# A change to a kernel

A Trainium2 kernel in Tile for eight cores. Each change is traced through the code before it is run; then its result is given, and at the end why.

## The inputs

From the reference program:

~~~python
D_MODEL = 2048
BATCH = 1
SEQ = 256
DEPTH = 2
GRID_W = 64
CTX_LEN = 256
HEAD_DIM = 128
BLOCK = 128
ROPE_THETA = 10000.0
EPS = 1e-6
NEG_INF = -1e30
A_HEADS = 8
A_KV_HEADS = 2
A_GROUP = A_HEADS // A_KV_HEADS
WINDOW = 128
A_WIDTH = A_HEADS * HEAD_DIM
A_KV = A_KV_HEADS * HEAD_DIM
B_WIDTH = 1024
HYENA_ORDER = 2
HYENA_BANDS = 16
HYENA_EMB = 1 + 2 * HYENA_BANDS
HYENA_HID = 64
SHORT_CONV = 3
DECAY_TARGET = 1e-2
DECAY_MAX = abs(math.log(DECAY_TARGET)) / 0.3
DECAY_MIN = abs(math.log(DECAY_TARGET)) / 1.5
C_HEADS = 8
C_KV_HEADS = 2
C_GROUP = C_HEADS // C_KV_HEADS
C_WIDTH = C_HEADS * HEAD_DIM
C_KV = C_KV_HEADS * HEAD_DIM
M_HEADS = 8
Q_LORA = 512
KV_LORA = 256
NOPE_DIM = 128
ROPE_DIM = 64
V_DIM = 128
QK_DIM = NOPE_DIM + ROPE_DIM
M_WIDTH = M_HEADS * V_DIM
BRANCH = A_WIDTH + B_WIDTH
EVEN_SPLIT = (A_WIDTH, A_KV, A_KV, 3 * B_WIDTH, BRANCH)
ODD_SPLIT = (C_WIDTH, C_KV, C_KV, Q_LORA, KV_LORA, ROPE_DIM, BRANCH)
EVEN_IN = sum(EVEN_SPLIT)
~~~

The reference program's inputs, by name, type and shape, before any split over the cores:

~~~text
x: bfloat16 [1, 256, 2048]
c: bfloat16 [1, 2048]
ctx: bfloat16 [1, 256, 2048]
c_ctx: bfloat16 [2048]
ada_w: bfloat16 [2, 2048, 6144]
ada_b: bfloat16 [2, 6144]
norm_g: bfloat16 [2, 2048]
w_out: bfloat16 [2, 2048, 2048]
ev_w_in: bfloat16 [1, 2048, 6656]
ev_qn_g: bfloat16 [1, 128]
ev_kn_g: bfloat16 [1, 128]
ev_sink: bfloat16 [1, 8]
ev_conv_w: bfloat16 [1, 3, 3072]
ev_conv_b: bfloat16 [1, 3072]
hy_w1: bfloat16 [1, 33, 64]
hy_b1: bfloat16 [1, 64]
hy_f1: bfloat16 [1, 64]
hy_w2: bfloat16 [1, 64, 64]
hy_b2: bfloat16 [1, 64]
hy_f2: bfloat16 [1, 64]
hy_w3: bfloat16 [1, 64, 4096]
hy_bias: bfloat16 [1, 2, 1024]
od_w_in: bfloat16 [1, 2048, 4416]
od_qn_g: bfloat16 [1, 128]
od_kn_g: bfloat16 [1, 128]
od_cq_g: bfloat16 [1, 512]
od_ckv_g: bfloat16 [1, 256]
od_wuq: bfloat16 [1, 512, 1536]
od_wukv: bfloat16 [1, 256, 2048]
od_mq_g: bfloat16 [1, 192]
od_mk_g: bfloat16 [1, 192]
~~~

## The kernel

This version passes the check below. Parts that the changes do not touch are left out, as marked.

~~~python
import math
import numpy as np
import ml_dtypes
import concourse.bass as bass
from concourse import mybir
BF = mybir.dt.bfloat16
F32 = mybir.dt.float32
FR = mybir.dt.float32r
ALU = mybir.AluOpType
ACT = mybir.ActivationFunctionType
AX = mybir.AxisListType
CB = ("core_a", "core_b", "hbm")
# ... lines 13 to 22 left out
def _tables():
# ... lines 24 to 38 left out
    def perm(n):
# ... lines 40 to 44 left out
        return p.T.copy()
# ... lines 46 to 72 left out
    t["ident"] = np.eye(128, dtype=np.float32)
    return t
def kernel(tc, ins, outs):
    nc = tc.nc
    V, S, P, T, DQ = nc.vector, nc.scalar, nc.gpsimd, nc.tensor, nc.sync
# ... lines 78 to 82 left out
    with es:
        cp = es.enter_context(tc.sbuf_pool(name="cp", bufs=1))
        wp = es.enter_context(tc.sbuf_pool(name="wp", bufs=1))
# ... lines 86 to 94 left out
        up = es.enter_context(tc.psum_pool(name="up", bufs=1))
        mp = es.enter_context(tc.psum_pool(name="mp", bufs=2))
        def acc(shape=(128, 512), dt=F32):
            return accp.tile(list(shape), dt, name="acc", tag="acc")
        def misc(shape=(128, 512), dt=F32):
            return mp.tile(list(shape), dt, name="misc", tag="misc")
        def mm(out, lhsT, rhs, start, stop):
            T.matmul(out, lhsT, rhs, start=start, stop=stop)
        def warm(n):
            pw = misc()
            for i in range(n):
                mm(pw[:], wo0[0][:, 0, 0:128], wo0[0][:, 0:2, :].rearrange("p a n -> p (a n)"), True, True)
        def tmp(shape, dt, tag, bufs=None):
# ... lines 108 to 149 left out
        S.dma_start(out=hw2[:], in_=ins["hy_w2"][0])
        zf = tmp((33, 256), F32, "zf")
        S.dma_start(out=zf[:], in_=tabs["zfeat"][:, :])
        hw1 = tmp((33, 64), BF, "hw1")
        S.dma_start(out=hw1[:], in_=ins["hy_w1"][0])
# ... lines 155 to 157 left out
        ident = cp.tile([128, 128], F32, name="ident")
        DQ.dma_start(out=ident[:], in_=tabs["ident"][:, :])
# ... lines 160 to 222 left out
        U0 = {(c, hl): wp.tile([128, 8, 512], BF, name=f"U0{c}{hl}", tag="u0" + "abcd"[2 * c + hl]) for c in range(2) for hl in range(2)}
# ... lines 224 to 229 left out
        def w0tail():
# ... lines 231 to 250 left out
            for i in (1, 0):
                if i == 0:
                    DQ.dma_start(out=w1r[:], in_=wod[:, :, 2048:2368])
                    DQ.dma_start(out=wuq[:], in_=ins["od_wuq"][0].rearrange("(k p) n -> p k n", p=128))
                    DQ.dma_start(out=wukv[:], in_=ins["od_wukv"][0].rearrange("(k p) n -> p k n", p=128))
# ... lines 256 to 266 left out
        wukv = wp.tile([128, 2, 256], BF, name="wukv")
# ... lines 268 to 286 left out
        def rows_bc(r, n=4, out=None):
            pb = out if out is not None else misc((128, 512))
            for i in range(n):
# ... lines 290 to 292 left out
                V.scalar_tensor_tensor(dl[:], identb[:], r[:, i:i + 1], dh[:], op0=ALU.mult, op1=ALU.subtract)
# ... lines 294 to 296 left out
        V.tensor_copy(identb[:], ident[:])
        pc = misc((128, 32), BF)
# ... lines 299 to 303 left out
        V.tensor_tensor(scb[:, 1].rearrange("p s k -> p (s k)"), cs[:], scb[:, 0].rearrange("p s k -> p (s k)"), op=ALU.subtract)
        xown = cp.tile([128, 2, 512], BF, name="xown")
        pxo = misc((128, 2, 512), BF)
# ... lines 307 to 310 left out
        pvh = misc((128, 20), BF)
# ... lines 312 to 316 left out
        pa01 = acc((128, 2, 2, 2))
# ... lines 318 to 323 left out
        def ada_mm(l, part, pa=None):
            pa = misc((128, 2, 2, 2)) if pa is None else pa
# ... lines 326 to 344 left out
        def sin_layer(ps, bi, fi):
# ... lines 346 to 349 left out
            V.tensor_scalar(n[:], n[:], MAGIC, None, op0=ALU.subtract)
# ... lines 351 to 362 left out
        def warm0(n):
            pw = misc()
# ... lines 365 to 379 left out
        p1 = misc((64, 256))
        mm(p1[:], hw1f[:], zf[:], True, True)
        warm0(1)
        prb = acc()
# ... lines 384 to 387 left out
        for i in range(4):
            V.tensor_scalar(dhl[:, 0, i, :], identb[:], rst[:, i:i + 1], None, op0=ALU.mult)
            if i == 0:
                V.tensor_tensor(rl0[:], rst[:], rh0[:], op=ALU.subtract)
# ... lines 392 to 398 left out
        pa00 = acc((128, 2, 2, 2))
# ... lines 400 to 407 left out
        for c in range(2):
# ... lines 409 to 413 left out
            for s in range(2):
                sl = slice(s * 256, s * 256 + 256)
                V.scalar_tensor_tensor(us[c, 1][:, sl], xa[:, c, sl], adar[0, 0][:, c, s:s + 1], us[c, 0][:, sl], op0=ALU.add, op1=ALU.subtract)
# ... lines 417 to 428 left out
        pz, px1, px2, pgb = acc(), acc(), acc(), acc()
        piece(pz, "z", 0)
        p2 = misc((64, 256))
# ... lines 432 to 436 left out
        V.tensor_tensor(h2h[:, 1, :], h2[:], h2h[:, 0, :], op=ALU.subtract)
# ... lines 438 to 442 left out
        for c in range(2):
            ph = misc((128, 4, 128))
# ... lines 445 to 452 left out
            V.tensor_tensor(sd[:, c, 1], hd[:, :, 0, :], hd[:, :, 1, :], op=ALU.subtract)
        piece(px1, "x1", 2)
        pn = misc((128, 2, 2, 128))
# ... lines 456 to 458 left out
        S.copy(hn[:], pn[:])
# ... lines 460 to 464 left out
        pvb = misc((128, 32), BF)
# ... lines 466 to 485 left out
        pny = misc((128, 2, 128))
# ... lines 487 to 495 left out
        S.copy(KD[:], KA[:])
        V.tensor_tensor(KD[0:1, 0], pny[0:1], hin[0:1], op=ALU.mult)
        next_phase("p2")
        def lc_tr(zt):
            pzt = misc((128, 2, 2, 128))
            for c in range(2):
                for s in range(2):
                    T.transpose(pzt[:, c, s, :], zt[:, s, c * 128:(c + 1) * 128], ident[:])
            zT = tmp((128, 2, 256), FR, "zT")
            S.copy(zT[:], pzt[:].rearrange("p c s n -> p c (s n)"))
            return zT
        def lc_dft(zT, order):
# ... lines 508 to 517 left out
            V.tensor_tensor(Y[:, 0:2], m1[:], m2[:], op=ALU.subtract)
# ... lines 519 to 524 left out
        def lc_inv(Y, zt, order, xm, zname):
            py = misc((128, 2, 256))
# ... lines 527 to 533 left out
        def tokss(ps, n, d, r_name, its=2):
            sq = tmp((128, 512), FR, "sq")
            S.activation(sq[0:d, 0:n], ps, ACT.Square)
            pss = misc((128, 4, 2))
# ... lines 538 to 552 left out
        def rope(o, n, tab, pm, d=128):
            pr = misc((128, 512))
# ... lines 555 to 560 left out
        def split(dst, src):
            S.copy(dst[0], src)
            V.tensor_tensor(dst[1], src, dst[0], op=ALU.subtract)
# ... lines 564 to 586 left out
        pkk = acc((128, 128))
        pvo = acc((128, 128))
# ... lines 589 to 598 left out
        S.copy(kvs[:, 256:384], pvo[:])
# ... lines 600 to 609 left out
        pssk = misc((128, 2))
# ... lines 611 to 613 left out
        pq = acc()
# ... lines 615 to 617 left out
        prk = rows_bc(rk, 1, out=acc())
# ... lines 619 to 638 left out
        qsc = cp.tile([128, 4], F32, name="qsc")
        V.tensor_scalar(qsc[:, 0:1], vec("eq"), 128 ** -0.5, None, op0=ALU.mult)
        V.tensor_scalar(qsc[:, 1:2], vec("oq"), 128 ** -0.5, None, op0=ALU.mult)
        V.tensor_scalar(qsc[:, 2:3], vec("mqn"), 192 ** -0.5, None, op0=ALU.mult)
        V.tensor_scalar(qsc[:, 3:4], vec("mqr"), 192 ** -0.5, None, op0=ALU.mult)
# ... lines 644 to 646 left out
        qn = gained(pq[:], qsc[:, 0:1], 512)
        sqq = tmp((128, 512), FR, "sq")
        S.activation(sqq[:], pq[:], ACT.Square)
        pga = acc()
# ... lines 651 to 658 left out
        S.copy(qhl[:, 0, :], qn[:])
        for h in range(2):
            V.tensor_copy(khl[:, h, :].rearrange("p (r t) -> p r t", r=4), KVG0[:, ds(kvh * 4, 4), h * 128:(h + 1) * 128])
        V.tensor_tensor(qhl[:, 1, :], qn[:], qhl[:, 0, :], op=ALU.subtract)
        P.tensor_copy(v0[:], KVG0[:, ds(kvh * 4, 4), 256:384])
        pssq = misc((128, 4, 2))
# ... lines 665 to 697 left out
        def av(e, dg, nk, oT, q0, vch):
            pp = misc((128, 512))
# ... lines 700 to 708 left out
        def score0(qt):
            lat = qt < 2
            nk, k0 = (512, 0) if lat else (256, 256)
            ps = up.tile([128, 512], F32, name="ps", tag=f"u{qt % 2}") if qt != 2 else acc()
# ... lines 713 to 724 left out
        pys = [acc((128, 2, 256)), acc((128, 2, 256))]
# ... lines 726 to 729 left out
        def pT0_of(qt):
            e, zs = ez[qt]
            n = NK0[qt] // 128
            pp = misc((128, 512))
# ... lines 734 to 736 left out
            (S.copy if qt % 2 else V.tensor_copy)(pT[:, 0:n * 128], pp[:, 0:n * 128])
# ... lines 738 to 746 left out
        po = [None, acc()]
# ... lines 748 to 790 left out
        V.tensor_tensor(b1[:, :, 1, :], adar[1, 0][:], b1[:, :, 0, :], op=ALU.subtract)
# ... lines 792 to 802 left out
        w1a.append(wp.tile([128, 4, 1024], BF, name="w1a2", tag="ob0"))
# ... lines 804 to 827 left out
        UG = [wp.tile([128, 8, 512], BF, name=f"UG{i}", tag="u0" + "ca"[i]) for i in range(2)]
# ... lines 829 to 837 left out
        for s in range(2):
            for c in range(2):
                V.scalar_tensor_tensor(ha[:, c, SL[s]], pys[s][:, c, :], gA[:, c, s:s + 1], xA[:, c, SL[s]], op0=ALU.mult, op1=ALU.add)
            for c in range(2):
                src = ha[:, c, SL[s]].rearrange("p (S t) -> p S t", S=8)
                S.copy(ut[:, :, c, 0, s, :], src)
                V.tensor_tensor(ut[:, :, c, 1, s, :], src, ut[:, :, c, 0, s, :], op=ALU.subtract)
# ... lines 845 to 849 left out
        pw = misc()
# ... lines 851 to 865 left out
        pss = misc((128, 4, 2))
# ... lines 867 to 873 left out
        for c in range(2):
            S.copy(ul[0][:, c, :].rearrange("p (S t) -> p S t", S=8), ut[:, :, c, 0, 0, :])
# ... lines 876 to 896 left out
        pmkv, pmq = acc((128, 2, 64)), acc((128, 4, 32))
# ... lines 898 to 906 left out
        for q_ in range(2):
            V.tensor_tensor(down[:, q_, :], ident[:, ds(tb * 32, 32)], rst1[:, ds(2 * q_ + kvh, 1)].to_broadcast([128, 32]), op=ALU.mult)
# ... lines 909 to 914 left out
        def bc_f32(pb, r, n, p=128, w=128):
            for i in range(n):
                d = tmp((128, 128), F32, "bcd", 6)
                if i % 2 == 0:
                    S.activation(d[0:p, 0:w], ident[0:p, 0:w], ACT.Copy, scale=r[:, i:i + 1])
                else:
                    V.tensor_scalar(d[0:p, 0:w], ident[0:p, 0:w], r[:, i:i + 1], None, op0=ALU.mult)
# ... lines 922 to 952 left out
        pk1 = acc((128, 2, 64))
# ... lines 954 to 958 left out
        psa = misc((64, 2, 2))
# ... lines 960 to 962 left out
        pmr = acc((128, 64))
# ... lines 964 to 981 left out
        pba = misc((128, 96))
        bc_f32(pba, ra, 1, 64, 64)
        da = tmp((64, 32), F32, "da")
        V.tensor_scalar(da[0:32, :], ident[0:32, 0:32], ra[0:32, 1:2], None, op0=ALU.mult)
# ... lines 986 to 989 left out
        psb = misc((64, 3, 2))
# ... lines 991 to 997 left out
        S.copy(mkv_v[:, :, 0, :], tmkv[:])
        V.tensor_tensor(tmq[:], tmqg[:], pba[:, 64:96].unsqueeze(1).to_broadcast([128, 4, 32]), op=ALU.mult)
        S.copy(mq_v[:, :, 0, :], tmq[:])
# ... lines 1001 to 1005 left out
        for i in range(2):
            S.activation(dr[i][:], ident[:], ACT.Copy, scale=rst1[:, i:i + 1])
# ... lines 1008 to 1011 left out
        def fill_a():
            yield V.tensor_tensor(mkv_v[:, :, 1, :], tmkv[:], mkv_v[:, :, 0, :], op=ALU.subtract)
            yield V.tensor_tensor(mq_v[:, :, 1, :], tmq[:], mq_v[:, :, 0, :], op=ALU.subtract)
# ... lines 1015 to 1023 left out
        pq1 = acc()
# ... lines 1025 to 1032 left out
        phr = misc((128, 2, 256))
        for a in range(2):
            for c in range(2):
                T.transpose(phr[:, a, c * 128:(c + 1) * 128], hs[:, c, a * 128:(a + 1) * 128], ident[:])
        pbb = misc((128, 3, 64))
        bc_f32(pbb[:].rearrange("p a t -> p (a t)"), rbb, 3, 64, 64)
        S.copy(h1r[:], phr[:])
        V.scalar_tensor_tensor(tk[:], tk[:], vec("ok"), pbb[:, 0:2, :], op0=ALU.mult, op1=ALU.mult)
        V.scalar_tensor_tensor(tmr[0:64], tmr[0:64], vec("mkr", 0, 64), pbb[0:64, 2:3, :], op0=ALU.mult, op1=ALU.mult)
        tl = tmp((128, 2, 32), F32, "tl")
        V.tensor_copy(tl[:], tk[:, :, 0:32])
        q1mm(4)
        pa12_mm(1)
        prk1 = misc((128, 3, 32))
        mm(prk1[:, 0:2, :], perm[:], tl[:], True, True)
        mm(prk1[0:64, 2, :], perm64[:], tmr[0:64, 0, 0:32], True, True)
        V.tensor_tensor(tk[:, :, 0:32], tl[:], r128o[:, 0:1, :].to_broadcast([128, 2, 32]), op=ALU.mult)
        rm = tmp((128, 2, 32), F32, "rm")
        rm2 = tmp((64, 2, 32), F32, "rm2")
        V.tensor_tensor(rm2[:, 1, :], tmr[0:64, 0, 0:32], r64o[:, 0, :], op=ALU.mult)
        ada_post(1, 2, pa12)
        gd = tmp((128, 2, 128), F32, "rdiag", 1)
        for c in range(2):
            S.activation(gd[:, c, :], ones_m[:], ACT.Copy, scale=adar[1, 2][:, c, 0:1])
        V.tensor_tensor(rm[:], prk1[:, 0:2, :], r128o[:, 1:2, :].to_broadcast([128, 2, 32]), op=ALU.mult)
        V.tensor_tensor(rm2[:, 0, :], prk1[0:64, 2, :], r64o[:, 1, :], op=ALU.mult)
        V.tensor_tensor(tk[:, :, 0:32], tk[:, :, 0:32], rm[:], op=ALU.add)
        V.tensor_tensor(tmr[0:64, 0, 0:32], rm2[:, 0, :], rm2[:, 1, :], op=ALU.add)
        split((ks_v[:, :, 0, :], ks_v[:, :, 1, :]), tk[:])
        split((mkr_v[0:64, 0, :], mkr_v[0:64, 1, :]), tmr[0:64, 0, :])
        cc.remote_dma_broadcast_einops(KVb[:], KSb[:], remote_sem=cc.sems[1], repeat="R p f -> S p R f")
        for i, d in enumerate((KVa[:], KVb[:])):
            cc.wait_inc(cc.sems[i], 16, acquire=[d])
        cctx.__exit__(None, None, None)
        V.tensor_copy(w1g[1][0:1, 0, 0:2], KSb[0:1, 0:2])
        load_w1g(1)
        load_wo1(0)
        load_wo1(1)
        def mqg(a, h):
            o = 256 + 64 * a + 32 * h
            return KVa[:, :, o:o + 32]
        def mkvg(a, h):
            o = 128 * a + 64 * h
            return KVa[:, :, o:o + 64]
        def krg(h):
            return KVb[0:64, :, 384 + 64 * h:448 + 64 * h]
        pg1 = [None, None]
        def gproj(h, k0, k1_):
            if k0 == 0:
                pg1[h] = acc()
                bias_mm(pg1[h][:, 256:260], lambda k: w1g[h][:, k, :], 128)
            for k in range(k0, k1_):
                mm(pg1[h][:, 0:256], w1g[h][:, k, :], ugr(k, 0), k == 0, k == 15)
        gb1 = tmp((128, 3, 2), F32, "gb1")
        pkn = acc()
        for a in range(2):
            for h in range(2):
                mm(pkn[:], wukv[:, a, 0:128], mkvg(a, h), a == 0 and h == 0, a == 1 and h == 1)
        pqn = up.tile([128, 512], F32, name="pqn", tag="u0")
        for a in range(4):
            for h in range(2):
                mm(pqn[:, 0:256], wuq[:, a, 0:128], mqg(a, h), a == 0 and h == 0, a == 3 and h == 1)
        pqr = up.tile([128, 512], F32, name="pqr", tag="u1")
        for a in range(4):
            for h in range(2):
                mm(pqr[0:64, 0:256], wuq[:, a, 128:192], mqg(a, h), a == 0 and h == 0, a == 3 and h == 1)
        skn = tmp((128, 512), FR, "sq")
        S.activation(skn[:], pkn[:], ACT.Square)
        sqn = tmp((128, 256), FR, "sq_n")
        sqr_ = tmp((64, 256), FR, "sq_r")
        qmr = tmp((64, 256), F32, "qmr")
        S.activation(sqn[:], pqn[:, 0:256], ACT.Square)
        S.activation(sqr_[:], pqr[0:64, 0:256], ACT.Square)
        S.activation(qmr[:], pqr[0:64, 0:256], ACT.Copy, scale=qsc[0:64, 3:4])
        q1mm(6)
        psm = misc((128, 8, 2))
        for i in range(4):
            mm(psm[:, i, :], skn[:, i * 128:(i + 1) * 128], ones1[:, 0:2], True, True)
        for i in range(2):
            mm(psm[:, 4 + i, :], sqn[:, i * 128:(i + 1) * 128], ones1[:, 0:2], True, True)
        for i in range(2):
            mm(psm[:, 6 + i, :], sqr_[:, i * 128:(i + 1) * 128], ones1[0:64, 0:2], True, True)
        prr = pqr[:, 256:512]
        mm(prr[0:64, :], perm64[:], qmr[:], True, True)
        rb1 = misc()
        for i in range(2):
            mm(rb1[:, i * 128:(i + 1) * 128], ones_m[:], dr[i][:], True, True)
        rbS = tmp((128, 256), F32, "rbS")
# ... lines 1121 to 1126 stand in the diff
        v1T = tmp((128, 8, 64), BF, "v1T")
        VG = KVb[:, :, 256:384].rearrange("p r (a t) -> p r a t", a=2)
        P.tensor_copy(v1T[:], VG[:, :, ds(kvh, 1), :].rearrange("p r o t -> p r (o t)"))
        mkvh = wp.tile([128, 2, 512], BF, name="mkvh", tag="ob1")
        for a in range(2):
            P.tensor_copy(mkvh[:, a, :].rearrange("p (r t) -> p r t", r=8), mkvg(a, 0))
        xm_ = tmp((128, 8), F32, "xm_")
        rmm = tmp((128, 8), F32, "rmm")
        V.tensor_scalar(xm_[:, 0:6], psm[:, 0:6, 0], 1.0 / 128, EPS, op0=ALU.mult, op1=ALU.add)
        V.tensor_scalar(xm_[:, 6:8], psm[:, 6:8, 0], 1.0 / 64, EPS, op0=ALU.mult, op1=ALU.add)
        kmn = wp.tile([128, 512], F32, name="kmn", tag="w1a0")
        qmnhl = tmp((128, 2, 256), BF, "qmnhl")
        qmrhl = tmp((64, 2, 256), BF, "qmrhl")
        S.activation(kmn[:], pkn[:], ACT.Copy, scale=vec("mkn"))
        S.activation(qmnhl[:, 0, :], pqn[:, 0:256], ACT.Copy, scale=qsc[:, 2:3])
        g1 = [None, None]
        def ggate(h):
            V.tensor_copy(gb1[:, h, 0:1], pg1[h][:, 258:259])
            t = tmp((128, 256), F32, "tg", 2)
            yield V.tensor_tensor(t[:], pg1[h][:, 0:256], rbS[:, 0:256], op=ALU.mult)
            V.tensor_tensor(gb1[:, h, 1:2], pg1[h][:, 256:257], gb1[:, h, 0:1], op=ALU.add)
            V.tensor_scalar(gb1[:, h, 0:1], gb1[:, h, 1:2], 0.5, None, op0=ALU.mult)
            yield
            th = tmp((128, 256), F32, "gth2", 2)
            yield S.activation(th[:], t[:], ACT.Tanh, scale=0.5, bias=gb1[:, h, 0:1])
            yield V.tensor_scalar(t[:], t[:], gb1[:, h, 1:2], None, op0=ALU.add)
            g1[h] = tmp((128, 256), F32, f"gate1{h}")
            yield V.scalar_tensor_tensor(g1[h][:], th[:], 1.0, t[:], op0=ALU.add, op1=ALU.mult)
        def score_c(qt):
            qs = slice(qt * 128, (qt + 1) * 128)
            ps = acc()
            for n_, (a, b) in enumerate(PASS):
                mm(ps[:], q1hl[:, a, qs], k1[:, b].rearrange("p r t -> p (r t)"), n_ == 0, n_ == 2)
            return ps
        tq = tmp((128, 256), F32, "tq")
        q1hl = tmp((128, 2, 256), BF, "q1hl")
        sq_q = tmp((128, 256), FR, "sq_q")
        q1 = tmp((128, 512), F32, "hq", 2)
        def fill_q():
# ... lines 1166 to 1174 stand in the diff
        V.tensor_tensor(tq[:], pq1[:, 0:256], rbS[:, 0:256], op=ALU.mult)
        V.tensor_tensor(gb1[:, 2, 1:2], pq1[:, 256:257], gb1[:, 2, 0:1], op=ALU.add)
# ... lines 1177 to 1195 stand in the diff
        V.tensor_tensor(rr[:], rr[:], rmm[:, 6:8], op=ALU.mult)
        dk, dq = [], []
        for r_, n_, dl_ in ((rmm, 4, dk), (rr, 2, dq)):
            for i in range(n_):
                d = tmp((128, 128), F32, "bcd", 6)
                dl_.append(d)
                if i % 2 == 0:
                    S.activation(d[:], ident[:], ACT.Copy, scale=r_[:, i:i + 1])
# ... lines 1204 to 1216 stand in the diff
        pqb = up.tile([128, 512], F32, name="pqb", tag="u1")
        for i in range(2):
            mm(pqb[:, i * 128:(i + 1) * 128], ones_m[:], dq[i][:], True, True)
        def fill_b():
            yield V.tensor_tensor(m[:], prq[:, 0:256], r128[:, 1, :], op=ALU.mult)
            yield
            yield V.tensor_tensor(q1[:, 0:256], m2[:], m[:], op=ALU.add)
            S.copy(q1hl[:, 0, :], q1[:, 0:256])
            yield
            yield
            yield V.tensor_tensor(q1hl[:, 1, :], q1[:, 0:256], q1hl[:, 0, :], op=ALU.subtract)
            yield V.tensor_tensor(kmn[:], kmn[:], pkb[:], op=ALU.mult)
            S.copy(kmnhl[:, 0, :], kmn[:])
            yield V.tensor_tensor(qmr[:], qmr[:], pqb[0:64, 0:256], op=ALU.mult)
            S.copy(qmrhl[:, 0, :], qmr[:])
            yield
            P.tensor_tensor(kmnhl[:, 1, :], kmn[:], kmnhl[:, 0, :], op=ALU.subtract)
            yield
            yield V.tensor_tensor(qmrhl[:, 1, :], qmr[:], qmrhl[:, 0, :], op=ALU.subtract)
        kmnhl = tmp((128, 2, 512), BF, "kmnhl")
        weave(rq1_chain, fill_b())
        V.tensor_scalar(nr[:, 0:2], rq1[:], -1.0, None, op0=ALU.mult)
        def score_m(qt):
            qs = slice(qt * 128, (qt + 1) * 128)
            ps = up.tile([128, 512], F32, name="psm", tag=f"u{qt}")
            for n_, (a, b) in enumerate(PASS):
                mm(ps[:], qmnhl[:, a, qs], kmnhl[:, b, :], n_ == 0, False)
            for n_, (a, b) in enumerate(PASS):
                mm(ps[:], qmrhl[:, a, qs], krg(b), False, n_ == 2)
            return ps
        def pT_of(e, dg, on_act):
            pp = misc((128, 512))
            for c in range(4):
                mm(pp[:, c * 128:(c + 1) * 128], e[:, c * 128:(c + 1) * 128], dg[:], True, True)
            pT = tmp((128, 512), BF, "sm_pT", 2)
            (S.copy if on_act else V.tensor_copy)(pT[:], pp[:])
            return pT
# ... lines 1254 to 1259 stand in the diff
            T.transpose(pvv[:, c, :], v1T[:, 2 * c:2 * c + 2, :].rearrange("p r t -> p (r t)"), identb[:])
        sc.append(score_c(1))
        nmc, ezc = [], []
        nmc.append(sm_max(sc[0], 512, nr[:, 0:1]))
        ezc.append(sm_exp(sc[0], 512, nmc[0], rq1[:, 0:1]))
        gproj(1, 0, 4)
        sm_ = [score_m(0), score_m(1)]
        nmc.append(sm_max(sc[1], 512, nr[:, 1:2]))
        ezc.append(sm_exp(sc[1], 512, nmc[1], rq1[:, 1:2]))
        v1 = tmp((128, 4, 128), BF, "v1")
        S.copy(v1[:], pvv[:])
        dgc = [sm_diag(ezc[0][1])]
        g0, g1_ = ggate(0), ggate(1)
        for _ in range(3):
            next(g0)
        nmm = [sm_max(sm_[0], 512, nr[:, 2:3])]
        ezm = [sm_exp(sm_[0], 512, nmm[0], rmm[:, 4:5])]
        pT = pT_of(ezc[0][0], dgc[0], True)
        dgc.append(sm_diag(ezc[1][1]))
        next(g0)
        nmm.append(sm_max(sm_[1], 512, nr[:, 3:4]))
        ezm.append(sm_exp(sm_[1], 512, nmm[1], rmm[:, 5:6]))
        pT2 = pT_of(ezc[1][0], dgc[1], False)
        for _ in g0:
            pass
        gproj(1, 4, 8)
        po1 = [acc(), acc()]
        av1(pT, po1[0], 0, v1)
        gproj(1, 8, 16)
        av1(pT2, po1[1], 0, v1)
        o1 = {(h, i): tmp((128, 128), BF, f"o1{h}{i}") for h in range(2) for i in range(2)}
        OG = {(h, i): wp.tile([128, 8, 128], BF, name=f"OG{h}{i}", tag=("oa", "w1a0", "idft", "w1r")[2 * h + i]) for h in range(2) for i in range(2)}
        cctx = tc.collective(replica_groups=G8, shared_outs=[t[:] for t in OG.values()], sems=4)
        cc = cctx.__enter__()
        def send_o(h, i, po):
            V.tensor_tensor(o1[h, i][:], po[:, 0:128], g1[h][:, i * 128:(i + 1) * 128], op=ALU.mult)
            cc.remote_dma_broadcast_einops(OG[h, i][:], o1[h, i][:], remote_sem=cc.sems[2 * h + i], repeat="R p f -> S p R f")
        send_o(0, 0, po1[0])
        dgm = [sm_diag(ezm[0][1])]
        dgm.append(sm_diag(ezm[1][1]))
        send_o(0, 1, po1[1])
        pT = pT_of(ezm[0][0], dgm[0], False)
        pT2 = pT_of(ezm[1][0], dgm[1], True)
        next(g1_)
        next(g1_)
        next(g1_)
        for _ in g1_:
            pass
        po2 = [acc(), acc()]
        av1(pT, po2[0], 0, vm)
        av1(pT2, po2[1], 0, vm)
        for i in range(2):
            send_o(1, i, po2[i])
        for k_ in OG:
            cc.wait_inc(cc.sems[2 * k_[0] + k_[1]], 16, acquire=[OG[k_][:]])
        cctx.__exit__(None, None, None)
        fo = [tmp((128, 256), BF, f"fo{a}") for a in range(2)]
        pf = [acc(), acc()]
        for a in range(2):
            for R in range(8):
                mm(pf[a][:, 0:256], OG[0, a][:, R, :], wo1[0][:, R, :], R == 0, False)
        for a in range(2):
            for R in range(8):
                mm(pf[a][:, 0:256], OG[1, a][:, R, :], wo1[1][:, R, :], False, R == 7)
            ft = tmp((128, 256), F32, "ft", 2)
            V.tensor_tensor(ft[:], pf[a][:, 0:256], grow[:], op=ALU.mult)
            V.tensor_tensor(fo[a][:], ft[:], h1r[:, a, :], op=ALU.add)
        FO = [wp.tile([128, 8, 256], BF, name=f"FO{a}", tag="u0" + "ca"[a]) for a in range(2)]
        gathers([(FO[a][:], fo[a][:]) for a in range(2)])
        for a in range(2):
            DQ.dma_start(out=outs[0][0, a * 128:(a + 1) * 128, :].rearrange("p (r n) -> p r n", r=8), in_=FO[a][:])
        man.__exit__(None, None, None)
        next_phase(None)
~~~

## The check

Each version is built for the chip and then run in the instruction-level simulator with its race detector on. The run must end, and the outputs must be finite and agree with the reference within bounds. A version can fail by a data race, a semaphore race, a deadlock, NaN or inf, wrong values, a read of memory that it has not written, or a refusal by the build. The simulator fills memory that was never written with NaN and refuses most reads of bytes that still belong to an earlier tile. Tile gives a tile its slot at its first write; tiles of one tag take their slots in the order in which the code first writes them, while other ready work may be reordered; a deadlock over slots is found when the kernel is built.

## Change 1, to the kernel above

~~~diff
--- before.py
+++ after.py
@@ -1121,6 +1121,10 @@
         S.copy(rbS[:], rb1[:, 0:256])
         q1mm(10)
         grow = tmp((128, 256), F32, "grow")
+        pg = misc((128, 256))
+        for c in range(2):
+            mm(pg[:, c * 128:(c + 1) * 128], gd[:, c, :], ident[:], True, True)
+        S.copy(grow[:], pg[:])
         k1 = wp.tile([128, 2, 8, 64], BF, name="k1", tag="ob0")
         KG = KVb[:, :, 0:256].rearrange("p r (a f) -> p r a f", a=2)
         P.tensor_copy(k1[:].rearrange("p h r t -> p r h t"), KG[:, :, ds(kvh, 1), :].rearrange("p r o (h t) -> p r (o h) t", h=2))
@@ -1166,9 +1170,10 @@
             m3 = tmp((128, 256), F32, "ropem2")
             yield V.tensor_tensor(m3[0:64], qmr[:], r64[:, 0, :], op=ALU.mult)
             m4 = tmp((128, 256), F32, "ropem")
+            yield
             yield V.tensor_tensor(m4[0:64], prr[0:64, 0:256], r64[:, 1, :], op=ALU.mult)
+            yield
             yield V.tensor_tensor(qmr[:], m3[0:64], m4[0:64], op=ALU.add)
-            yield V.scalar_tensor_tensor(qmnhl[:, 1, :], pqn[:, 0:256], qsc[:, 2:3], qmnhl[:, 0, :], op0=ALU.mult, op1=ALU.subtract)
         nr = tmp((128, 4), F32, "nr")
         weave(rsqrt_g(rmm[:], xm_[:], None, 8), fill_q())
         V.tensor_copy(gb1[:, 2, 0:1], pq1[:, 258:259])
@@ -1177,19 +1182,16 @@
         V.tensor_scalar(tq[:], tq[:], gb1[:, 2, 1:2], None, op0=ALU.add)
         S.activation(q1[:, 0:256], tq[:], ACT.Copy, scale=qsc[:, 1:2])
         S.activation(sq_q[:], tq[:], ACT.Square)
-        gproj(0, 0, 16)
-        pg = misc((128, 256))
-        for c in range(2):
-            mm(pg[:, c * 128:(c + 1) * 128], gd[:, c, :], ident[:], True, True)
-        pvm = acc((128, 4, 128))
-        for c in range(4):
-            for a in range(2):
-                mm(pvm[:, c, :], mkvh[:, a, c * 128:(c + 1) * 128], wukv[:, a, 128:256], a == 0, a == 1)
+        gproj(0, 0, 8)
         prq = misc((128, 512))
         psq = misc((128, 2, 2))
         mm(prq[:, 0:256], perm[:], q1[:, 0:256], True, True)
         for i in range(2):
             mm(psq[:, i, :], sq_q[:, i * 128:(i + 1) * 128], ones1[:, 0:2], True, True)
+        pvm = acc((128, 4, 128))
+        for c in range(4):
+            for a in range(2):
+                mm(pvm[:, c, :], mkvh[:, a, c * 128:(c + 1) * 128], wukv[:, a, 128:256], a == 0, a == 1)
         rr = tmp((128, 2), F32, "rr")
         V.scalar_tensor_tensor(rr[:], xm_[:, 4:6], -2.0, rmm[:, 4:6], op0=ALU.mult, op1=ALU.mult)
         V.tensor_scalar(nr[:, 2:4], rmm[:, 4:6], -1.0, None, op0=ALU.mult)
@@ -1204,13 +1206,13 @@
                 else:
                     V.tensor_scalar(d[:], ident[:], r_[:, i:i + 1], None, op0=ALU.mult)
         m2 = tmp((128, 256), F32, "ropem2")
+        V.scalar_tensor_tensor(qmnhl[:, 1, :], pqn[:, 0:256], qsc[:, 2:3], qmnhl[:, 0, :], op0=ALU.mult, op1=ALU.subtract)
         V.tensor_tensor(m2[:], q1[:, 0:256], r128[:, 0, :], op=ALU.mult)
         m = tmp((128, 256), F32, "ropem")
         rq1 = tmp((128, 2), F32, "rq1")
         rq1_chain = rsqrt_g(rq1[:], psq[:, 0:2, 0], 1.0 / 128, 2)
         vm = tmp((128, 4, 128), BF, "vm")
         S.copy(vm[:], pvm[:])
-        S.copy(grow[:], pg[:])
         pkb = up.tile([128, 512], F32, name="pkb", tag="u0")
         for i in range(4):
             mm(pkb[:, i * 128:(i + 1) * 128], ones_m[:], dk[i][:], True, True)
@@ -1254,6 +1256,7 @@
         def av1(pT, oT, q0, v):
             for c in range(4):
                 mm(oT[:, q0:q0 + 128], v[:, c, :], pT[:, c * 128:(c + 1) * 128], c == 0, c == 3)
+        gproj(0, 8, 16)
         sc = [score_c(0)]
         pvv = misc((128, 4, 128), BF)
         for c in range(4):
~~~

### Trace

1. Hunks in diff order.
 - (a) `pg` (tag misc, PSUM), its two matmuls from `gd`, and `S.copy(grow[:], pg[:])` move up, ahead of `k1`.
 - (b) `fill_q` gains two bare yields and loses the `qmnhl[:, 1, :]` subtraction.
 - (c) `gproj(0, 0, 16)` becomes `gproj(0, 0, 8)`; the old `pg` block goes; `pvm` (tag acc) moves behind `prq` and `psq`.
 - (d) The `qmnhl` subtraction lands after the `dk`/`dq` loop, before `m2`.
 - (e) The late `S.copy(grow[:], pg[:])` goes.
 - (f) `gproj(0, 8, 16)` is added before `score_c(0)`.

2. Hunk (a), slots. Pool `mp` has two banks under tag misc. The first writes run `prk1`, `psm`, `rb1`, `pg`, `prq`, `psq`, the same sequence as before. `pg` needs the slot of `psm` or `rb1`. `rb1` ends at `S.copy(rbS[:], rb1[:, 0:256])`, just ahead. `psm` ends at the two `xm_` operations on V, which stand after `pg` in the code. Could `pg` wait on work that waits on `pg`? `xm_` needs only the `psm` matmuls, issued earlier on TensorE. The new reader of `pg` is on ScalarE, and no printed V operation between `psm` and `xm_` takes `grow` or `kmn`. So whichever slot `pg` takes, its release does not pass through `pg`.

3. Hunk (a), data. `gd` is filled by `S.activation(gd[:, c, :], ones_m[:], ...)` for c = 0 and 1, well before. `ident` is loaded at the start. The output is 256 fp32, 1024 bytes, inside one 2 KiB bank. Each of the two matmuls starts and stops its own group. The second start clears the bank's bits but not the data of columns 0 to 127, by the Trainium skill's page on PSUM, and nothing accumulates afterwards. `grow` is a named tile whose first use is `V.tensor_tensor(ft[:], ...)` near the end. ScalarE reads PSUM legally and writes SBUF.

4. Followers on misc. `prq` and `psq` now come after `S.copy(grow[:], pg[:])` in the code, so both slots are released by earlier-written lines: `rb1` by `rbS`, `psm` by `xm_`, `pg` by `grow`. Formerly the read of `pg` stood after the matmuls of `psq` in the code; the new order shortens the wait of `psq` for that read.

5. Hunk (b). The yields of `fill_q` are m3, bare, m4, bare, add: five where there were four. The body of `weave` is left out. If it stopped at the shorter generator, the final add could be lost. `fill_b` has 11 yields and is woven with the same `rsqrt_g` and must run to its end, since `qmrhl[:, 1, :]` comes from its last one. Five is well below that. `prr` is still read before `pqb` takes tag u1, and `m2` still follows `m3` on its tag.

6. Hunk (d). The subtraction reads `pqn`, in tag u0, and `pkb` is the next tile of u0. The code writes the subtraction, which reads `pqn`, before the `pkb` matmuls, and `pkb` waits for the release of `pqn`. The subtraction itself needs `qmnhl[:, 0, :]` from `S.activation(qmnhl[:, 0, :], ...)` and `qsc`, both earlier. It has one PSUM tensor input, one SBUF tensor, and a pointer scalar, all starting at partition 0, so the two-PSUM-input and quadrant limits are untouched. Its reader `score_m` comes after.

7. Hunks (c) and (f), accumulation. First trip: k = 0 starts after `bias_mm` has written columns 256 to 259; clearing bits keeps those data. k = 7 neither starts nor stops. The second call begins with `k0 == 8`, so no new `acc()`, and runs k = 8 to 15, stop at 15. Between them TensorE writes `prq`, `psq`, `pvm`, `pkb`, `pqb`, which are separate live tiles. Does any start clear the open group's bits? Bits are cleared per bank, and PSUM tiles are padded to whole banks. `gproj(1, ...)` is already split so.

8. Tag acc. First-write order stays `pg1[0]`, `pvm`, `sc[0]`, `sc[1]`, `pg1[1]`. Pool `accp` has four slots under tag acc. At `pg1[1]` the live ones are `pg1[0]`, `sc[0]`, `sc[1]`, `pg1[1]`; `pvm` has gone through `S.copy(vm[:], pvm[:])`, `pq1` through `tq` and `gb1`, `pkn` through `kmn`. `ggate(0)` reads `pg1[0]` only after k = 15 in the code. `vm` still follows `pvm`, which reads `mkvh` written earlier by P.

9. Operands of the later half. `w1g[0]` and `ugr(k, 0)` are read later than before. Tags `u0c` and `u0a` are next taken by `FO` at the very end, and the printed tiles in between use other tags. The slot of `w1g` is in a left-out line.

10. Weighing. No fault follows from the printed lines. The riskiest new access is `pg` taking a misc slot before the `xm_` reads of `psm`; it closes because `V.tensor_scalar(xm_[:, 0:6], psm[:, 0:6, 0], ...)` depends on nothing behind `pg`. The forecast is that the version should pass.

Verdict before the run: it passes the check (chance of passing: 90 in 100).

### Result

The version passed the check.

## Why change 1 passed

A near version deadlocked:

~~~text
concourse.bass_interp.DeadlockException: Deadlock detected!
Tile OG01_2378 (needed by I-2381, InstRemoteDMABroadcastHostgenTriggerAnt from kernel.py::1296) is waiting for a slot of tag 'w1a0' of pool 'wp' (bufs=1); all of that tag's slots are held by kmn_2106.
Tile pkb_2199 (needed by I-2200, InstMatmult from kernel.py::102) is waiting for a slot of tag 'u0' of pool 'up' (bufs=1); all of that tag's slots are held by pqn_2033.
If the tiles on a line above must be live at the same time, raise bufs= for their tag or give some of them another tag.
[cut]
~~~

From that version to this one:

~~~diff
--- before.py
+++ after.py
@@ -1207,4 +1207,5 @@
                     V.tensor_scalar(d[:], ident[:], r_[:, i:i + 1], None, op0=ALU.mult)
         m2 = tmp((128, 256), F32, "ropem2")
+        V.scalar_tensor_tensor(qmnhl[:, 1, :], pqn[:, 0:256], qsc[:, 2:3], qmnhl[:, 0, :], op0=ALU.mult, op1=ALU.subtract)
         V.tensor_tensor(m2[:], q1[:, 0:256], r128[:, 0, :], op=ALU.mult)
         m = tmp((128, 256), F32, "ropem")
@@ -1230,5 +1231,4 @@
             S.copy(kmnhl[:, 0, :], kmn[:])
             yield V.tensor_tensor(qmr[:], qmr[:], pqb[0:64, 0:256], op=ALU.mult)
-            V.scalar_tensor_tensor(qmnhl[:, 1, :], pqn[:, 0:256], qsc[:, 2:3], qmnhl[:, 0, :], op0=ALU.mult, op1=ALU.subtract)
             S.copy(qmrhl[:, 0, :], qmr[:])
             yield
~~~

The riskiest move is the `qmnhl[:, 1, :]` subtraction, because it is the last reader of `pqn`, which holds the only slot of tag `u0` in pool `up`. The next `u0` tile is `pkb`. In the passing version the subtraction stands after the `dk`/`dq` loop and before `m2`, ahead of the `pkb` matmuls. Its inputs, `pqn`, `qsc` and `qmnhl[:, 0, :]`, come from earlier lines that need nothing from `pkb`. So `pqn` is released and `pkb` gets the slot.

The near version kept the same subtraction inside `fill_b`, behind `yield V.tensor_tensor(kmn[:], kmn[:], pkb[:], op=ALU.mult)`, which reads `pkb`. The message says `pkb_2199` waits for tag `u0`, held by `pqn_2033`. The likely cycle is that `pkb` needed `pqn`'s last read, while that read stood behind the read of `pkb` in VectorE's order. The second line, `OG01_2378` waiting on `kmn_2106` in `w1a0`, follows from it: `kmn` cannot be finished without `pkb`.

The deciding rule, from the message and the slot rule: with `bufs=1`, on an engine that issues its instructions in the order written, the old tile's last reader must not stand behind a reader of its successor. Tile found this while building, so no near program reached a chip; chip behaviour of the passing version was not run.

The trace in hindsight. The forecast was right. Step 6 decided it: the subtraction is written before the `pkb` matmuls, so `pqn` is released first. Step 10 ranked `pg` against `psm` as the riskiest access, whereas the near version's message names `pkb` and `pqn` on `u0`. Step 5's count of 11 yields in `fill_b` holds (6 yielding an instruction, 5 bare), and `qmrhl[:, 1, :]` does come from the last. Step 5 rested on the unprinted body of `weave`, step 9 on the unprinted slot of `w1g`; the pass settles both doubts for this version in the simulator.

To carry over. When a read of a PSUM tile in a one-slot tag is moved, check that it stands before the first reader of the next tile of that tag on the same engine.
